# A change to a kernel

A Trainium2 kernel in raw Bass. Each change is traced through the code before it is run; then its result is given, and at the end why.

## The inputs

From the reference program:

~~~python
D_MODEL = 2048
BATCH = 1
SEQ = 256
DEPTH = 1
CHUNK = 64
EPS = 1e-6
S5_GROUPS = 32
S5_GROUP_DIM = 16
S5_WIDTH = S5_GROUPS * S5_GROUP_DIM
S5_STATE = 64
S5_DT_MIN = 1e-3
S5_DT_MAX = 1e-1
HG_HEADS = 6
HG_DK = 128
HG_DV = 128
HG_KEY_WIDTH = HG_HEADS * HG_DK
HG_WIDTH = HG_HEADS * HG_DV
ML_HEADS = 4
ML_DH = 192
ML_WIDTH = ML_HEADS * ML_DH
ML_CONV = 4
MIX_WIDTH = S5_WIDTH + HG_WIDTH + ML_WIDTH
N_BRANCH = 3
FFN_DIM = 5632
FFN_CONV = 3
IN_WIDTHS = (S5_WIDTH,
             HG_KEY_WIDTH, HG_KEY_WIDTH,
             HG_WIDTH, HG_WIDTH,
             ML_WIDTH, ML_WIDTH, ML_WIDTH,
             ML_HEADS, ML_HEADS,
             N_BRANCH * D_MODEL)
IN_TOTAL = 12040
_first_inputs = first_inputs
_narrow_inputs = first_inputs
MLA_HEADS = 8
Q_LORA = 512
KV_LORA = 512
QK_NOPE = 128
QK_ROPE = 64
V_DIM = 128
ROPE_THETA = 10000.0
Q_BLOCK = 128
DIL_HEADS = 8
DIL_DIM = 128
DIL_PATTERNS = ((128, 1), (512, 4), (2048, 16))
DIL_BLOCK = 64
N_BRANCH_2 = 2
def setup_inputs(seed=0):
    out = dict(first_inputs(seed))
    for name, value in second_inputs(seed + 1).items():
        if name != "x":
            out[name + "_2"] = value
    return out
def setup_inputs(seed=0):
    import zlib
    import numpy as np
    out = dict(_drawn_inputs(seed))
    spreads = {}
    factors = {'g_mix_2': 8.0,
     'b_gate_2': 8.0,
     'g_cq_2': 8.0,
     'w_uq_2': 8.0,
     'g_ckv_2': 8.0,
     'w_ukv_2': 6.286,
     'g_q_nope_2': 8.0,
     'g_q_rope_2': 8.0,
     'g_k_nope_2': 8.0,
     'g_k_rope_2': 8.0,
     'g_q_dil_2': 64.0,
     'g_k_dil_2': 64.0,
     'w_o_mla_2': 6.285,
     'g_ffn_2': 29.765}
    for name, (base, spread) in spreads.items():
        noise = np.random.default_rng([zlib.crc32(name.encode()), seed]).standard_normal(out[name].shape)
        drawn = base * np.exp(spread * noise) if base else spread * noise
        out[name] = __import__('jax').numpy.asarray(drawn.astype(out[name].dtype))
    for name, factor in factors.items():
        out[name] = (out[name] * factor).astype(out[name].dtype)
    return out
~~~

## The kernel

This version passes the check below. Parts that the changes do not touch are left out, as marked.

~~~python
from contextlib import ExitStack
import numpy as np
import concourse.bass as bass
from concourse import mybir
F32 = mybir.dt.float32
R32 = mybir.dt.float32r
I32 = mybir.dt.int32
ALU = mybir.AluOpType
ACT = mybir.ActivationFunctionType
AX = mybir.AxisListType
P = 128
T = 256
TB = T // P
D = 2048
KT = D // P
EPS = 1e-6
RING = 4
UNIT = KT * P
AHEAD = 2
S5_TILES = 4
S5_STATES = 16
S5_STEPS = 8
S5_SIDE = 16
S5_ROWS = 32
HG = 6
ML = 4
ML_DH = 192
ML_TILES = 6
FF = 5632
# ... lines 30 to 35 stand in the diff
SLOPES = [2.0 ** -(h + 1) for h in range(HEADS)]
MASKED = -1e30
TWO_PI = 2 * np.pi
PI_HI, PI_MID = 6.28125, 0.0019350051879882812
PI_LO = TWO_PI - PI_HI - PI_MID
ROUND = 1.5 * 2 ** 23
PI_IN = 3.1415925
VEC = [("mix_norm", 16), ("final_norm", 16), ("ffn_norm", 16), ("g_mix", 16), ("g_ffn", 16),
       ("b_gate", 32), ("ffn_conv", 4 * 88), ("ml_conv", 5 * 6), ("s5_d", 4), ("b_glu", 4), ("hg_lb", 6),
       ("hg_norm", 6), ("ml_norm", 6), ("g_cq", 4), ("g_ckv", 4), ("g_q_nope", 1), ("g_k_nope", 1),
       ("g_q_rope", 2), ("g_k_rope", 2), ("g_q_dil", 1), ("g_k_dil", 1), ("lam_re", 16), ("lam_im", 16),
       ("log_dt", 16), ("b_ig", 1), ("b_fg", 1)]
VAT, _n = {}, 0
for _name, _w in VEC:
    VAT[_name] = _n
    _n += _w
VCOLS = _n
U0, CX0, F0, O0, Q0, OG0 = 0, 4, 10, 16, 22, 28
M_TILES = 34
PIECES = []
for _h in range(ML):
    _j = 3 * (_h // 2)
    PIECES.append([(_j, 0, 128, 0), (_j + 1, 0, 64, 128)] if _h % 2 == 0
                  else [(_j + 1, 64, 128, 0), (_j + 2, 0, 128, 64)])
HEAD_ORDER = [8, 9, 10, 0, 11, 1, 12, 2, 13, 3, 14, 4, 15, 5, 6, 7]
IN2, GATES2, TOKENS2 = 26, 32, 8
GATES, HALF = 48, UNIT // 2
GATES_FED = 46
def gate_of(c):
    if c < KT:
        return (0 if c < 4 else 1), c
    return (2, c - 2 * KT) if c >= 2 * KT else ((1 if c < 20 else 0), c - KT)
def gate_tile(c):
    for first, last, at in ((0, 20, 62), (20, 38, 28), (38, 46, 82), (46, 48, 90)):
        if first <= c < last:
            return at + c - first
GATE_TILE = {gate_of(c): gate_tile(c) for c in range(GATES)}
WHOLE2 = 3
SPLIT2 = IN2 + GATES2 + TOKENS2
class Count:
    def __init__(self, sem):
        self.sem, self.base, self.i, self.per, self.k = sem, 0, None, 0, 0
    def add(self, n=1):
        self.k += n
    def value(self):
        if self.i is None or self.per == 0:
            return self.base + self.k
        return self.i * self.per + (self.base + self.k)
    def enter(self, i, per):
        self.base, self.k, self.i, self.per = self.base + self.k, 0, i, per
    def leave(self, rounds):
        assert self.k == self.per, (self.k, self.per)
        self.base, self.k, self.i, self.per = self.base + self.per * rounds, 0, None, 0
class Units:
    def __init__(self, landed, rounded, lowered, consumed, drained):
        self.pos = 0
        self.landed, self.rounded, self.lowered, self.consumed, self.drained = (
            [Count(s) for s in sems] for sems in (landed, rounded, lowered, consumed, drained))
    def next(self, drained=True, split=False):
        s = self.pos % RING
        self.pos += 1
        self.landed[s].add(16)
        before, free = self.consumed[s].value(), self.drained[s].value()
        self.consumed[s].add()
        if split:
            self.rounded[s].add()
            self.lowered[s].add()
        if drained:
            self.drained[s].add()
        return s, self.landed[s].value(), before, self.consumed[s].value(), free
    def enter(self, i, turns=1, drained=1, split=0):
        self.turns = turns
        for counts, per in ((self.landed, 16), (self.rounded, split), (self.lowered, split),
                            (self.consumed, 1), (self.drained, drained)):
            for c in counts:
                c.enter(i, per * turns)
    def leave(self, n):
        self.pos += (n - 1) * self.turns * RING
        for c in self.landed + self.rounded + self.lowered + self.consumed + self.drained:
            c.leave(n)
    def skip(self, n, drained=True, split=False):
        for _ in range(n):
            self.next(drained, split)
    def align(self, slot):
        while self.pos % RING != slot:
            self.pos += 1
    def token_flags(self, odd):
        return [(q < 2) == odd for q in range(RING)]
    def token_banks(self, odd):
        return [(self.pos + q) % RING for q, kept in enumerate(self.token_flags(odd)) if kept]
    def skip_tokens(self, groups, first=False):
        for g in range(groups):
            for kept in self.token_flags((g % 2 == 1) != first):
                self.next(kept, True)
    def all_drained(self):
        return [(c.sem, c.value()) for c in self.drained]
def build(nc, t, out):
    with ExitStack() as ctx:
        def sb(name, shape, dt=F32):
            return ctx.enter_context(nc.sbuf_tensor(name, shape, dt))
        def alias(name, base, shape, at=0, more=0):
# ... lines 137 to 145 stand in the diff
        w_if = sb("w_if", [P, KT, 32 + ML])
        ones = sb("ones", [P, P])
        acol = sb("acol", [P, TB, ML])
        lb = sb("lb", [P, 4, HG])
        s5c = sb("s5c", [P, 16, S5_STATES])
        s5p = sb("s5p", [P, S5_STEPS, 2, S5_STATES])
        small = sb("small", [P, 2, 8])
        xms = sb("xms", [P, T])
        xrs = sb("xrs", [P, T])
        xtmp = sb("xtmp", [P, T])
        sb("arena_pad", [P, -nc.sbuf_base % 128 // 4])
        ARENA = nc.sbuf_bytes_remaining // 4 // 16 * 16
        arena = sb("arena", [P, ARENA])
        arena_base = nc.sbuf_base - ARENA * 4
        def tiles(at, n):
            assert at + n * T <= ARENA, (at + n * T, ARENA)
            return arena[:, at:at + n * T].rearrange("p (k t) -> p k t", t=T)
# ... lines 163 to 170 stand in the diff
               for k in range(n)]
        in2_high, in2_low = [x[:, 0] for x in in2], [x[:, 1] for x in in2]
        out_both = alias("out_both", arena_base, [P, 2, KT, T], 46)
        out_high, out_low = out_both[:, 0], out_both[:, 1]
        y_high, y_low = alias("y_high", arena_base, [P, 12, T], 4), alias("y_low", arena_base, [P, M_TILES, T], 0)
        u_high = alias("u_high", arena_base, [P, S5_TILES, T], 127)
# ... lines 177 to 188 stand in the diff
        W = 94 * T
        CONV, CA, QH, KH = tiles(78 * T, 6), MT[:, CX0:CX0 + 6], tiles(W + 6 * T, 6), tiles(W + 12 * T, 6)
        rows = arena[0:ML, W + 18 * T:W + 24 * T].rearrange("p (k t) -> p k t", t=T)
        MB, TH = tiles(W + 24 * T, 4), tiles(W + 28 * T, 4)
        PM = arena[:, W:W + 6 * T].rearrange("p (h c) -> p h c", h=ML)
        HH, MSQ = CA, QH
        HK, HPR, HX1 = tiles(W, 6), tiles(W + 6 * T, 6), tiles(W + 12 * T, 6)
        HX0, HF, HQ = MT[:, CX0:CX0 + 6], MT[:, F0:F0 + 6], MT[:, Q0:Q0 + 6]
        PD = tiles(W + 18 * T, 6)
        PO = arena[:, W + 24 * T:W + 27 * T].rearrange("p (h c) -> p h c", h=HG)
        hmask = arena[:, W + 33 * T:W + 37 * T].bitcast(I32).rearrange("p (l c) -> p l c", l=8)
        HO, HSQ = HX1, HX0
        SR, SI = tiles(W, 4), tiles(W + 4 * T, 4)
        turns = [(tiles(82 * T, 4), tiles(86 * T, 4))] + [(tiles(W + 16 * T, 4), tiles(W + 20 * T, 4))] * 3
        tmp_r, tmp_i = tiles(W + 24 * T, 4), tiles(W + 28 * T, 4)
        GA = tiles(W + 33 * T, 4)
        s5_b, s5_c = arena[:, 12 * T:16 * T], arena[:, W + 12 * T:W + 16 * T]
# ... lines 206 to 212 stand in the diff
        in2_rs = arena[:, 44 * T:45 * T]
        P2 = tiles(8 * T, 26)
        VD = arena[:, 34 * T:42 * T].rearrange("p (b h c) -> p b h c", b=TB, c=P)
        G2 = tiles(46 * T, GATES2)
        out_sum = tiles(62 * T, KT)
        QN, QR, KN = tiles(0, 8), tiles(127 * T, 4), tiles(78 * T, 8)
        VM = arena[:, 86 * T:94 * T].rearrange("p (b h c) -> p b h c", b=TB, c=P)
        SQE, MSE, RSE = tiles(78 * T, 8), tiles(86 * T, 1), tiles(87 * T, 1)
        SQ, MS, RS = tiles(94 * T, 8), tiles(102 * T, 8), tiles(110 * T, 8)
        band = tiles(118 * T, 6)
        CQ, CKV, KR = P2[:, 0:4], P2[:, 4:8], P2[:, 8:10]
        QD, KD = P2[:, 10:18], P2[:, 18:26]
        OA = P2[:, 0:8]
        ES = [SQ[:, 0:2], SQ[:, 2:4]]
        PS = [SQ[:, 4:6], SQ[:, 6:8]]
        BS = [RS[:, 4:6], RS[:, 6:8]]
        bank = [ctx.enter_context(nc.psum_tensor(f"bank{i}", [P, 2, T], F32)) for i in range(4)]
        late = ctx.enter_context(nc.psum_tensor("late", [P, 4, 2, T], F32))
        bank += [late[:, i] for i in range(4)]
        bank_row = [b[:].rearrange("p a t -> p (a t)") for b in bank]
        def sem(name):
            return ctx.enter_context(nc.semaphore(name))
        landed = [sem(f"unit_landed{s}") for s in range(RING)]
        rounded = [sem(f"unit_rounded{s}") for s in range(RING)]
        lowered = [sem(f"unit_lowered{s}") for s in range(RING)]
        consumed = [sem(f"unit_consumed{s}") for s in range(RING)]
        drained = [sem(f"bank_drained{s}") for s in range(RING)]
        x_landed = [sem(f"x_landed{g}") for g in range(4)]
        gain_landed, vec_landed, cst_landed = sem("mix_norm_landed"), sem("vec_landed"), sem("cst_landed")
        start_rounded, start_lowered = sem("start_rounded"), sem("start_lowered")
        start_squared, start_summed = sem("start_squared"), sem("start_squares_summed")
        factor_turned, mix_done, h_normed = sem("token_factor_turned"), sem("mix_function_done"), sem("h_normalised")
        hmask_landed, band_landed, x_stored = sem("hmask_landed"), sem("band_landed"), sem("x_stored")
        ones_set = sem("ones_set")
        dve_chain, act_chain = sem("dve_chain"), sem("act_chain")
        norm_squared, norm_summed = sem("norm_squared"), sem("norm_summed")
        norm_mean, norm_rooted, norm_done = sem("norm_mean"), sem("norm_rooted"), sem("norm_done")
        norm_rows, norm_spread = sem("norm_rows_ready"), sem("norm_rows_spread")
        conv_ready, conv_act, qk_ready = sem("ml_conv_ready"), sem("ml_conv_act"), sem("ml_qk_ready")
        if_summed, rows_abs, rows_log, rows_ready, rows_thr = (sem("ml_if_summed"), sem("ml_rows_abs"),
                                                               sem("ml_rows_log"), sem("ml_rows_ready"),
                                                               sem("ml_rows_threshold"))
        cast_done, cast_taken = sem("ml_broadcast_done"), sem("ml_broadcast_taken")
        ml_scored, ml_arg, ml_exp, ml_p = sem("ml_scored"), sem("ml_arg"), sem("ml_exp"), sem("ml_p")
        ml_den_taken = sem("ml_den_taken")
        ml_den, ml_rden, ml_num, ml_h = sem("ml_den"), sem("ml_rden"), sem("ml_num"), sem("ml_h")
        ml_done = sem("ml_done")
        hg_x, hg_scored, hg_taken, hg_out, hg_kept = (sem("hg_x"), sem("hg_scored"), sem("hg_taken"),
                                                      sem("hg_out"), sem("hg_kept"))
        hg_done = sem("hg_done")
        lb_arg, lb_exp = sem("hg_bound_arg"), sem("hg_bound_exp")
        s5_arg, s5_fn = sem("s5_arg"), sem("s5_function")
        s5_fed, s5_in, s5_states = sem("s5_fed"), sem("s5_input_turned"), sem("s5_states")
        s5_c_made = sem("s5_output_matrix_made")
        s5_pre, s5_gelu = sem("s5_pre"), sem("s5_gelu")
        s5_gate, s5_done = sem("s5_gate"), sem("s5_done")
        s5_b_landed, s5_c_landed, s5_out = sem("s5_b_landed"), sem("s5_c_landed"), sem("s5_out")
        h_rounded, h_lowered = sem("h_rounded"), sem("h_lowered")
        half_landed = [sem(f"half_landed{s}") for s in range(RING)]
        half_rounded = [sem(f"half_rounded{s}") for s in range(RING)]
        half_lowered = [sem(f"half_lowered{s}") for s in range(RING)]
        half_consumed = [sem(f"half_consumed{s}") for s in range(RING)]
        silu_pair, ff_done, conv_made = sem("silu_pair"), sem("ff_act_done"), sem("ff_conv_made")
        half_copied = sem("ff_low_half_copied")
        x_normed, gains_made = sem("x_normalised"), sem("mix2_gains_made")
        raw_squared2, raw_summed2 = sem("raw_squared_with_gain"), sem("raw_squares_with_gain_summed")
        merged_rounded, merged_lowered = sem("merged_rounded"), sem("merged_lowered")
        y_rounded, y_lowered = sem("y_rounded"), sem("y_lowered")
        y2_rounded, y2_lowered = sem("y2_rounded"), sem("y2_lowered")
        raw_rounded, raw_lowered = sem("raw_rounded"), sem("raw_lowered")
        raw_squared, raw_summed = sem("raw_squared"), sem("raw_squares_summed")
        acts_rounded, acts_lowered = sem("acts_rounded"), sem("acts_lowered")
        last_acts_lowered = sem("last_acts_lowered")
        down_drained = [sem(f"down_drained{b}") for b in range(2)]
        at_scored, at_max, at_exp, at_p = sem("at_scored"), sem("at_max"), sem("at_exp"), sem("at_p")
        at_turned, at_pt, at_out, at_kept = sem("at_turned"), sem("at_pt"), sem("at_out"), sem("at_kept")
        at_bias = sem("at_bias")
        in2_made, gate2_summed, gate2_done = sem("in2_made"), sem("gate2_summed"), sem("gate2_done")
        key_turned = sem("key_rope_turned")
        block = ctx.enter_context(nc.Block())
# ... lines 293 to 332 left out
        def _(sp):
# ... lines 334 to 366 left out
            def load_half(src, cols=HALF, after=None):
# ... lines 368 to 374 left out
            def load_gate(c):
                m, n = gate_of(c)
                for half in range(2):
                    load_half(t["w_gates"][KT * m + n][:, half * HALF:(half + 1) * HALF])
# ... lines 379 to 395 left out
            for half in range(2):
                load_half(t["w_glu"][0][:, half * HALF:(half + 1) * HALF])
# ... lines 398 to 436 left out
        def _(pe):
            units = Units(landed, rounded, lowered, consumed, drained)
            down_free = [Count(s) for s in down_drained]
            for c in down_free:
                c.base = 1
# ... lines 442 to 580 left out
            def down(m):
                pe.wait_ge(acts_lowered, SPLIT_UP * (m + 1))
                with pe.Fori(0, 8) as i:
# ... lines 584 to 586 left out
                    for b in range(2):
                        pe.wait_ge(down_drained[b], down_free[b].value())
                        down_free[b].add()
                        for q in range(4):
                            s, _, _, _, _ = units.next(False, split=True)
                            pe.wait_ge(lowered[s], units.lowered[s].value())
                            for k in range(DOWN):
# ... lines 594 to 596 left out
                                if n == FF_TILES - 2:
                                    pe.wait_ge(last_acts_lowered, 2 * m + 2)
                                c = slice(k * P, (k + 1) * P)
                                mm(bank[4 + b][:], w_high[:, s, c], acts_both[:, :, n], n == 0, False)
                                last = mm(bank[4 + b][:, 1], w_low[:, s, c], acts_high[:, n], False, n == FF_TILES - 1)
# ... lines 602 to 636 left out
            def gate():
# ... lines 638 to 641 left out
                for half in range(2):
                    s, _, _, _, _ = halves.next(half == 1, True)
                    pe.wait_ge(half_rounded[s], halves.rounded[s].value())
                    for j in range(KT // 2):
                        k, c = KT // 2 * half + j, slice(j * P, (j + 1) * P)
                        mm(bank[at][:, 0], half_high[:, s, c], h_high[:, k], k == 0, False)
                        mm(bank[at][:, 0], half_high[:, s, c], h_low[:, k], False, False)
# ... lines 649 to 959 left out
        def _(act):
# ... lines 961 to 1141 left out
            def round_gate():
                for half in range(2):
                    s, there, _, _, _ = halves_ahead.next(False, split=True)
                    act.wait_ge(half_landed[s], there)
                    A(half_high[:, s], half_raw[:, s], ACT.Copy).then_inc(half_rounded[s], 1)
# ... lines 1147 to 1233 left out
            def round_act(n):
                A(acts_high[:, bass.ds(n, 1)], ACTS[:, bass.ds(n, 1)], ACT.Copy).then_inc(acts_rounded, 1)
# ... lines 1236 to 1268 left out
            def feed_forward():
# ... lines 1270 to 1274 left out
                last = FF_TILES - 2
                pair_round(21, [UNIT] * 2 + [DOWN * P] * 2, (False, False))
                act.wait_ge(consumed[(units.pos - 1) % RING], units.consumed[(units.pos - 1) % RING].value())
                A(acts_high[:, SPLIT_UP:last], ACTS[:, SPLIT_UP:last], ACT.Copy).then_inc(acts_rounded, 1)
                act.wait_ge(ff_done, acts.value())
                A(acts_high[:, last:], ACTS[:, last:], ACT.Copy).then_inc(acts_rounded, 1)
# ... lines 1281 to 1400 left out
        def _(dve):
# ... lines 1402 to 1613 left out
            def lower_gate():
                for half in range(2):
                    s, _, _, _, _ = half_units.next(False, split=True)
                    dve.wait_ge(half_rounded[s], half_units.rounded[s].value())
                    tt(half_low[:, s], half_raw[:, s], half_high[:, s].bitcast(F32), SUB).then_inc(half_lowered[s], 1)
# ... lines 1619 to 1642 left out
            def s5_turn(f, part):
# ... lines 1644 to 1649 left out
                c4, s4, t4 = (x.rearrange("p n (a b) -> p n a b", b=S5_SIDE) for x in (*turns[f], tiles((4 if f else 74) * T, 4)))
# ... lines 1651 to 1820 left out
            def merge(pair, third, high, low, split):
                base = merges[0]
# ... lines 1823 to 1825 left out
                def lower_merged(n):
                    dve.wait_ge(merged_rounded, KT * base + n + 1)
# ... lines 1828 to 1933 left out
            def gate_pair(n):
                a, b = GATE_TILE[0, n], GATE_TILE[1, n]
                return tiles(a * T, b - a + 1)[:, ::b - a]
# ... lines 1937 to 1971 left out
            def pair_round(i, cols, made, first=False):
                for j in range(2):
# ... lines 1974 to 1982 left out
                    tt(ACTS[:, bass.ds(i * 2 + j, 1)], cv[:, 2 * j:2 * j + 1], cv[:, 2 * j + 1:2 * j + 2])\
                        .then_inc(ff_done, 1)
            def feed_forward(made, links):
# ... lines 1986 to 2002 left out
                for part in (slice(SPLIT_UP, FF_TILES - 2), slice(FF_TILES - 2, FF_TILES)):
                    acts.add()
                    dve.wait_ge(acts_rounded, acts.value())
                    tt(acts_low[:, part], ACTS[:, part], acts_high[:, part].bitcast(F32), SUB)\
# ... lines 2007 to 2010 left out
            base = units.pos
# ... lines 2012 to 2090 left out
            def lower_ahead(u):
                while ahead.pos - base < min(SPLIT2, u + AHEAD + 1):
# ... lines 2093 to 2206 left out
        def _(pool):
# ... lines 2208 to 2210 left out
            def lower_acts():
                with pool.Fori(0, SPLIT_UP) as i:
# ... lines 2213 to 2216 left out
                    lower(acts_low[:, c], ACTS[:, c], acts_high[:, c]).then_inc(acts_lowered, 1)
# ... lines 2218 to 2246 left out
def host_layout(g):
    a = {}
    w = g["w_in"][0]
    at = np.cumsum([0, 512, 768, 768, 768, 768, 768, 768, 768, 4, 4])
# ... lines 2251 to 2277 left out
    swap = np.stack([np.arange(FF_TILES), FF_TILES + np.arange(FF_TILES)], axis=1).ravel()
# ... lines 2279 to 2303 left out
    taps = np.concatenate([g["ffn_conv_w"][0], g["ffn_conv_b"]], axis=0).reshape(4, 2 * FF_TILES, P)
# ... lines 2305 to 2356 left out
~~~

## The check

Each version is built for the chip and then run in the instruction-level simulator with its race detector on. The run must end, and the outputs must be finite and agree with the reference within bounds. A version can fail by a data race, a semaphore race, a deadlock, NaN or inf, wrong values, a read of memory that it has not written, or a refusal by the build. The simulator fills memory that was never written with NaN and refuses most reads of bytes that still belong to an earlier tile. The race detector takes semaphore waits and drains, with what follows from them, as order. Queue order serves between TensorE's matmuls and transposes, except in the row-tile case below; on another engine it does not order a compute instruction's write after an earlier compute instruction's read, whatever the distance. It also counts as data races, when nothing orders them, two engines on one PSUM bank and 32-partition quadrant, reads included; two matmuls from different row tiles of one tiling mode into one bank and quadrant; and two Pool instructions in which different Q7 cores both read or both write the same 16 partitions, the cores being counted from each operand's start partition. A wait on an engine's compute instruction covers its earlier compute instructions. Most reads of SBUF or PSUM bytes last written under another tensor's name are refused, padding included.

## Change 1, to the kernel above

~~~diff
--- before.py
+++ after.py
@@ -30,6 +30,7 @@
 FF_TILES = FF // P
 DOWN = FF_TILES // 4
 W_SHIFT = 960
+IN2_SHIFT, UP_SHIFT, ACTS_SHIFT = 32, 48, 64
 LATE = 12
 SPLIT_UP = 34
 HEADS = 8
@@ -137,9 +138,11 @@
             return nc.alloc_sbuf_tensor_at(name, shape, R32, offset=base + at * T * 4 + more)
         ring = sb("ring", [P, RING, UNIT])
         ring_base = nc.sbuf_base - RING * UNIT * 4
+        sb("ring_pad", [P, 32])
         xT = sb("xT", [P, KT, T])
         hT = sb("hT", [P, KT, T])
         hT_base = nc.sbuf_base - KT * T * 4
+        sb("hT_pad", [P, 32])
         vec = sb("vec", [P, VCOLS])
         cst = sb("cst", [P, 3, P])
         pick = sb("pick", [P, 3, 2 * HEADS - 1])
@@ -163,8 +166,8 @@
         w_low = alias("w_low", ring_base, [P, RING, UNIT])
         w_high = alias("w_high", arena_base, [P, RING, UNIT], 94, W_SHIFT)
         mix_high, mix_low = (alias(f"mix_{n}", arena_base, [P, KT, T], a) for n, a in (("high", 46), ("low", 62)))
-        in2_early = alias("in2_early", hT_base, [P, 8, 2, T])
-        in2_mid = alias("in2_mid", arena_base, [P, 3, 2, T], 88)
+        in2_early = alias("in2_early", hT_base, [P, 8, 2, T], 0, IN2_SHIFT)
+        in2_mid = alias("in2_mid", arena_base, [P, 3, 2, T], 88, ACTS_SHIFT)
         in2_next = alias("in2_next", arena_base, [P, 1, 2, T], 127)
         in2_late = alias("in2_late", arena_base, [P, KT - LATE, 2, T], 0)
         in2 = [part[:, k] for part, n in ((in2_early, 8), (in2_mid, 3), (in2_next, 1), (in2_late, KT - LATE))
@@ -177,12 +180,14 @@
         h_high, h_low = alias("h_high", arena_base, [P, KT, T], 46), alias("h_low", hT_base, [P, KT, T])
         half_raw = ring[:, 0:2].rearrange("p s (q c) -> p (s q) c", c=HALF)
         half_low = alias("half_low", ring_base, [P, RING, HALF])
-        half_high = alias("half_high", ring_base, [P, RING, HALF], 2 * UNIT // T)
+        half_high = alias("half_high", ring_base, [P, RING, HALF], 2 * UNIT // T, 64)
         y2_all, y2_band = alias("y2_all", arena_base, [P, HEADS, T], 0), alias("y2_band", arena_base, [P, HEADS, T], 26)
         y2_low = alias("y2_low", arena_base, [P, 26, T], 0)
-        up_early, up_late = alias("up_early", hT_base, [P, 8, 2, T]), alias("up_late", arena_base, [P, 8, 2, T], 78)
+        up_early, up_late = (alias(name, base, [P, 16 * T + 8], at, UP_SHIFT - 16)[:, 4:4 + 16 * T]
+                             .rearrange("p (k a t) -> p k a t", a=2, t=T)
+                             for name, base, at in (("up_early", hT_base, 0), ("up_late", arena_base, 78)))
         ups = [part[:, k] for part in (up_early, up_late) for k in range(8)]
-        acts_both = alias("acts_both", arena_base, [P, 2, FF_TILES, T], 0)
+        acts_both = alias("acts_both", arena_base, [P, 2, FF_TILES, T], 0, ACTS_SHIFT)
         acts_low, acts_high = acts_both[:, 0], acts_both[:, 1]
         MT = tiles(0, M_TILES)
         VN = arena[:, 34 * T:46 * T].rearrange("p (b h c) -> p b h c", b=TB, c=P)
@@ -206,7 +211,7 @@
         c_re, c_im, c_new, c_tmp = (arena[:, a * T:(a + 2) * T].rearrange("p (n c) -> p n c", c=S5_ROWS)
                                     for a in (106, 108, 102, 104))
         powers = arena[:, 90 * T:94 * T].rearrange("p (j n a) -> p j n a", j=4, a=S5_SIDE)
-        ACTS = tiles(0, FF_TILES)
+        ACTS = tiles(ACTS_SHIFT // 4, FF_TILES)
         cv = tiles(127 * T, 4)
         sum2, square2 = arena[:, 129 * T:130 * T], arena[:, 130 * T:131 * T]
         final_rs, mix2_rs = arena[:, 42 * T:43 * T], arena[:, 43 * T:44 * T]
~~~

### Trace

**Step 1. Hunks in order.**
- New constants `IN2_SHIFT, UP_SHIFT, ACTS_SHIFT = 32, 48, 64`.
- `ring_pad` and `hT_pad`, 128 bytes per partition each, after `ring` and after `hT`.
- `in2_early` moves 32 bytes up from `hT_base`; `in2_mid` moves to arena tile 88 plus 64 bytes.
- `half_high` moves 64 bytes up. `up_early`/`up_late` become flat aliases of `16 * T + 8` words at +32 bytes, viewed from word 4. `acts_both` moves 64 bytes up.
- `ACTS` moves `64 // 4 = 16` words up.
- No semaphore, PSUM bank, loop bound or wait is altered.

**Step 2. Space.** One arena tile is T·4 = 1024 bytes.
- Before the arena: `ring` 32768, `xT` 16384, `hT` 16384, `vec` 586·4 = 2344, `cst` 1536, `pick` 180, `w_if` 2304, `ones` 512, `acol` 32, `lb` 96, `s5c` 1024, `s5p` 1024, `small` 64, and `xms`, `xrs`, `xtmp` 3072. The sum is 77724, and the pads make it 77980.
- The arena must hold 131 tiles (`tiles(127 * T, 4)`), or 134144 bytes, giving 212124.
- The Trainium skill's SBUF page gives about 208 KiB usable. That leaves about 700, from which `arena_pad` takes at most 124 and any rounding of `vec` and `pick` a few dozen.
- Both pads are multiples of 128, so `arena_pad` keeps its size. The space fits.

**Step 3. Do the hT aliases stay inside their pad?** `in2_early` is 16 tiles at +32, so it ends at hT + 16416. `up_early` starts at +32, is 16384 + 32 bytes long and ends at hT + 16448. `hT_pad` reaches hT + 16512, and `hT_base` is taken before the pad. Neither alias reaches `vec`.

**Step 4. ACTS against acts_low.** `ACTS` tile n begins at n·1024 + 64. `acts_both[:, 0]` tile n begins at the same byte, so `tt(acts_low[:, part], ACTS[:, part], acts_high[:, part]...)` still works elementwise in place. `ACTS` ends at 44·1024 + 64, exactly where `acts_high` tile 0 starts. This pair is consistent.

**Step 5. half_high.** Slot s covers ring bytes 16448 + 4096·s to 20544 + 4096·s. Slot 3 ends at 32832, and `ring_pad` reaches 32896, so the end is covered. Slot 1 covers 20544 to 24640, while ring slot 3 starts at 24576. Slot 1 therefore takes 64 bytes of ring slot 3, where it formerly stayed in ring slot 2. Is its write ordered after the last use of ring slot 3, and is the next load of slot 3 ordered after its reads? `round_gate` shows only `act.wait_ge(half_landed[s], there)`. The waits in `load_half` and at the later change back to full units are left out, so this remains open.

**Step 6. in2_mid.** It covers 88·1024 + 64 to 94·1024 + 64. `w_high` begins at 94·1024 + 960, so the 64 spilled bytes lie in the gap below it. `VM` ends at tile 94 and is not touched by the spill. `SQ` starts at tile 94, and its first tile also covers the start of `w_high` slot 0; the waits before `SQ`'s first write are left out. No fault shows here.

**Step 7. up_late against w_high.** `up_late` has the allocation 78·1024 + 32 to 94·1024 + 64, with its data from 78·1024 + 48 to 94·1024 + 48. The top is below `w_high` at 94·1024 + 960. The upper edge is clear.

**Step 8. up_late against acts_high.** Tile n of `acts_high` starts at (44 + n)·1024 + 64.
- n = 0: 44·1024 + 64 to 45·1024 + 64.
- n = 16: 60·1024 + 64 to 61·1024 + 64.
- n = 33: 77·1024 + 64 to 78·1024 + 64.

In the version before, tile 33 ended at 78·1024, the first byte of `up_late`. This is what `SPLIT_UP = 34` marks: 44 + 34 = 78. Now tile 33 ends at 78·1024 + 64, while `up_late` data begins at 78·1024 + 48. The overlap is 16 bytes: `up_late[:, 0, 0, 0:4]`, which is `ups[8]`, plane 0, tokens 0 to 3. The lower pad, 78·1024 + 32 to +48, lies under tile 33 as well. `UP_SHIFT` being smaller than `ACTS_SHIFT` makes the two meet.

**Step 9. Is tile 33 written while ups[8] is still needed?**
- DVE's `pair_round` writes `ACTS` tile `i * 2 + j`, so tile 33 belongs to pair i = 16. The last pair is `pair_round(21, ...)`, tiles 42 and 43.
- `round_act(n)` performs `A(acts_high[:, bass.ds(n, 1)], ACTS[:, bass.ds(n, 1)], ACT.Copy)` for a single tile with no wait on `consumed`.
- The tail, `A(acts_high[:, SPLIT_UP:last], ...)` for tiles 34 to 41, stands after `act.wait_ge(consumed[(units.pos - 1) % RING], ...)`. Only tiles from 34 on are held until the up matmuls end, because only those used to lie over `up_late`.
- Pool's `lower_acts` likewise runs `pool.Fori(0, SPLIT_UP)` over the early tiles.

The `round_act` calls are in lines left out. The split at 34, with the guard printed only for the later part, places tiles 0 to 33 in the up loop. Tile 33 then follows pair 16, with pairs 17 to 21 still multiplying `ups`, `ups[8]` included.

**Step 10. Could a wait order the two accesses?** The chain pair 16 matmuls, then DVE, then `ff_done`, then `round_act(33)` can order the write after pair 16's reads. It says nothing of pair 17's reads on TensorE, which runs ahead while the activation chain of pair 16 finishes. For a write before a read, TensorE would have to learn of ScalarE's write through a wait; TensorE's printed waits on lowered activations are in `down`, after the up projection. Even such a wait would leave `ups[8]` overwritten. The architecture page of the Trainium skill says engines synchronise only through semaphores, and no printed semaphore separates these two.

**Step 11. Which form is met first?** If TensorE has read `ups[8]` for pair 17 before the ScalarE write, the write is an unordered write after read: a data race. If a read that is ordered after the write follows, it meets four words last written under `acts_both`, which the name rule refuses. Pairs 18 to 21 would meet that refusal for certain. TensorE normally being into pair 17 when pair 16's activation is rounded makes the race the earlier event. Wrong values would only follow later.

**Step 12. Weighing.** The space, the hT pads, the in-place `ACTS`/`acts_low` pair and the upper edge of `up_late` hold. The `half_high` slot 1 spill is a possible race resting on unseen waits. The firm fault is the 16-byte overlap of `acts_high` tile 33 with `ups[8]`. The forecast is a data race between ScalarE's rounding write and TensorE's up-projection reads, with a refused read as the nearest alternative.

Verdict before the run: it fails with a data race (chance of passing: 7 in 100).

### Result

The version failed with a data race.

~~~text
RaceCondition: Single-core race (core 0)
WRITE(acts_both_70) without proper synchronization with prior op READ(up_late_69) which is PE instruction #8091, but this WRITE is only synchronized with PE instructions through #8073.
Prior Instruction I-5843 :  PE Matmult out=[dt.float32@bank3_set:[[512, 128], [1, 256]]] in=[dt.float32r@up_late_69_set+4:[[4104, 128], [1, 256]], dt.float32r@w_low_49_set+7168:[[8192, 128], [1, 128]]] start_tensor_calc=False stop_tensor_calc=False tile_size=(128, 128) tile_position=(0, 0) 
Current Instruction I-10416 : ACT Activation wait:S[ff_act_done]>=34 out=[dt.float32r@acts_both_70_set+19712:[[22528, 128], [1, 256]]] in=[dt.float32@arena_set+8464:[[33680, 128], [1, 256]], 0, 1, 0] func=ActivationFunctionType.Copy  update:S[acts_rounded]++1
~~~

## Trying a fix

Steps 8 to 11 found this. `acts_both` word 19712 is 77·256, tile 33 of `acts_high`; `arena` word 8464 is its source; `up_late` word 4 opens `ups[8]`, plane 0. The ACT write is ordered through PE #8073, the read is #8091. A repair must separate the bytes.

~~~diff
--- before.py
+++ after.py
@@ -31,5 +31,5 @@
 DOWN = FF_TILES // 4
 W_SHIFT = 960
-IN2_SHIFT, UP_SHIFT, ACTS_SHIFT = 32, 48, 64
+IN2_SHIFT, UP_SHIFT, ACTS_SHIFT = 32, 80, 64
 LATE = 12
 SPLIT_UP = 34
~~~

`up_late` is now allocated from 78·1024 + 64, exactly where `acts_high` tile 33 ends, so even its unused first words are clear. It ends at 94·1024 + 96, below `w_high` at +960; `up_early` ends at hT + 16480, inside the pad's 16512. No count or space total changes. `ACTS` tile 41 now reaches 64 bytes into `final_rs`, and the `half_high` spill remains; either may hide a later fault in left-out lines. Chance of passing: 77 in 100.

The patched version passed the check.

The run confirms that moving the `up_late` alias clear of tile 33 removes the race and that no later fault stops the check; the patched version was not run on a chip. The patch cures the fault with no added wait and gives up only the value 48 of `UP_SHIFT`. Separating the bytes is not the only possible repair, as the text before the patch has it: holding the write of tile 33 until the last up matmul has read `ups[8]`, as the wait on `consumed` does for the tiles from `SPLIT_UP` on, would order the two accesses as well. The risks named in the forecast, `ACTS` tile 41 over `final_rs` and the `half_high` spill, did not show in this run. The printed code shows no second place to mend.

## Why change 1 failed

The deciding rule, from the Trainium skill's architecture page, is that engines synchronise only through semaphores. In the kernel before, the same `round_act`, which does not wait for the later up matmuls, was safe by address alone: tile 33 ended at 78·1024, where `up_late` began, and only the tiles from `SPLIT_UP` on wait for the last up matmuls. A chip would be harmed: ScalarE can overwrite an operand that TensorE still multiplies.

The trace in hindsight. Steps 8 to 10 decided it, and they hold: the 16-byte overlap, then the missing order after pair 16.

Step 9 inferred the `round_act` calls from left-out lines; the message's wait `S[ff_act_done]>=34` bears them out for tile 33. The refused read that step 11 expects in pairs 18 to 21 was not reached, since the race ended the run.

Step 5 left `half_high` slot 1's 64 bytes in ring slot 3 open, and step 6 left the waits before `SQ` open. The patched version keeps the shifts of `half_high` and `in2_mid`, so the check found no fault there. That settles nothing about a chip.

To carry over. When aliases over one arena are shifted by different byte amounts, recompute the end of the last tile written early against the start of the neighbour still being read, since a guard that starts at a split index such as `SPLIT_UP` covers only the tiles from that index on.
